# A change to a kernel

A Trainium2 kernel in Tile. Each change is traced through the code before it is run; then its result is given, and at the end why.

## The inputs

From the reference program:

~~~python
D_MODEL = 1024
BATCH = 1
SEQ = 512
DEPTH = 1
N_MIXERS = 4
CHUNK = 64
CONV_K = 5
PLE_DIM = 256
GDN_QK_HEADS = 8
GDN_V_HEADS = 16
GDN_HEAD_DIM = 128
GDN_KEY_WIDTH = GDN_QK_HEADS * GDN_HEAD_DIM
GDN_VAL_WIDTH = GDN_V_HEADS * GDN_HEAD_DIM
GDN_CONV_CH = 2 * GDN_KEY_WIDTH + GDN_VAL_WIDTH
GDN_IN = GDN_CONV_CH + GDN_VAL_WIDTH + 4 * GDN_V_HEADS
M2_D_INNER = 2 * D_MODEL
M2_HEAD_DIM = 64
M2_HEADS = M2_D_INNER // M2_HEAD_DIM
M2_GROUPS = 4
M2_HEADS_PER_GROUP = M2_HEADS // M2_GROUPS
M2_STATE = 128
M2_CONV_CH = M2_D_INNER + 2 * M2_GROUPS * M2_STATE
M2_IN = M2_D_INNER + M2_CONV_CH + 2 * M2_HEADS
HG_EXPAND = 128
HG_HEADS = D_MODEL // HG_EXPAND
HG_WIDTH = HG_HEADS * HG_EXPAND
HG_IN = 5 * HG_WIDTH
GLA_HEADS = 4
GLA_KEY_WIDTH = D_MODEL // 2
GLA_VAL_WIDTH = D_MODEL
GLA_K = GLA_KEY_WIDTH // GLA_HEADS
GLA_V = GLA_VAL_WIDTH // GLA_HEADS
GLA_GATE_RANK = 16
GLA_GATE_TEMP = 16.0
GLA_IN = 2 * GLA_KEY_WIDTH + 2 * GLA_VAL_WIDTH + 2 * GLA_GATE_RANK
~~~

The reference program's inputs, by name, type and shape:

~~~text
x: float32 [1, 512, 1024]
p: float32 [1, 1, 512, 256]
gdn_w_in: float32 [1, 1024, 6208]
gdn_conv_w: float32 [1, 5, 4096]
gdn_a_log: float32 [1, 2, 16]
gdn_dt_bias: float32 [1, 2, 16]
gdn_norm_w: float32 [1, 128]
gdn_w_out: float32 [1, 2048, 1024]
m2_w_in: float32 [0, 1024, 5184]
m2_conv_w: float32 [0, 5, 3072]
m2_conv_b: float32 [0, 3072]
m2_a_log: float32 [0, 2, 32]
m2_dt_bias: float32 [0, 2, 32]
m2_d: float32 [0, 32]
m2_norm_w: float32 [0, 2048]
m2_w_out: float32 [0, 2048, 1024]
hg_w_in: float32 [0, 1024, 5120]
hg_lb_logits: float32 [1, 1024]
hg_norm_w: float32 [0, 128]
hg_w_out: float32 [0, 1024, 1024]
gla_w_in: float32 [0, 1024, 3104]
gla_w_gk: float32 [0, 2, 16, 512]
gla_b_gk: float32 [0, 2, 512]
gla_norm_w: float32 [0, 256]
gla_w_out: float32 [0, 1024, 1024]
ln_g: float32 [1, 2, 1024]
ln_b: float32 [1, 2, 1024]
moe_w_group: float32 [1, 1024, 4]
moe_b_group: float32 [1, 4]
moe_w_router: float32 [1, 1024, 32]
moe_b_router: float32 [1, 32]
moe_w_gate: float32 [1, 4, 8, 1024, 256]
moe_w_up: float32 [1, 4, 8, 1024, 256]
moe_w_down: float32 [1, 4, 8, 256, 1024]
pe_w_gate: float32 [1, 1024, 1024]
pe_w_proj: float32 [1, 256, 1024]
~~~

## The kernel

This version passes the check below. Parts that the changes do not touch are left out, as marked.

~~~python
from contextlib import ExitStack
import concourse.bass as bass
import concourse.tile as tile
from concourse import mybir
from concourse._compat import with_exitstack
F32 = mybir.dt.float32
F32R = mybir.dt.float32r
BF16 = mybir.dt.bfloat16
I32 = mybir.dt.int32
AF = mybir.ActivationFunctionType
OP = mybir.AluOpType
AX = mybir.AxisListType
PSUM = bass.MemoryType.PSUM
P = 128
S = 512
D = 1024
KT = 8
NC_ = 4
NH = 16
NP = 8
ALPHA = 2.0 ** 0.25
EPS = 1e-6
LN_EPS = 1e-5
NEG = -1.0e30
VS = 2
RA = 8
RB = 4
WS = 3
@with_exitstack
def program(ctx: ExitStack, tc: tile.TileContext, a: dict, out: bass.AP, dbg=None):
    nc = tc.nc
    V, A, G, T = nc.vector, nc.scalar, nc.gpsimd, nc.tensor
    consts = ctx.enter_context(tc.tile_pool(name="consts", bufs=1, side="left"))
    psum = ctx.enter_context(tc.tile_pool(name="psum", bufs=2, space=PSUM))
    cst = consts.tile([P, 6, P], F32, name="cst")
    nc.sync.dma_start(cst, a["cst"])
    ident, UI, US, LI, LS, ones = (cst[:, i, :] for i in range(6))
    cvw = consts.tile([P, 32, 5], F32, name="cvw")
    nc.sync.dma_start(cvw, a["conv_w"])
    gdnv = consts.tile([P, 2, 32], F32, name="gdnv")
    nc.sync.dma_start(gdnv[:, 0], a["a_log"].to_broadcast([P, 32]))
    nc.sync.dma_start(gdnv[:, 1], a["dt_bias"].to_broadcast([P, 32]))
    nw = consts.tile([P, 1], F32, name="nw")
    nc.sync.dma_start(nw, a["norm_w"])
    negm = consts.tile([P, 2, P], F32, name="negm")
# ... lines 46 to 48 left out
    big = tl.enter_context(tc.tile_pool(name="big", bufs=1, side="left"))
    wp = tl.enter_context(tc.tile_pool(name="wp", bufs=4, side="left"))
    hd = tr.enter_context(tc.tile_pool(name="hd", bufs=4, side="right"))
    wk = tr.enter_context(tc.tile_pool(name="wk", bufs=2, side="right"))
    dramp = ctx.enter_context(tc.tile_pool(name="dramp", bufs=1, space=bass.MemoryType.DRAM))
    xh = big.tile([P, KT, S], F32R, name="xh")
    xl = big.tile([P, KT, S], F32R, name="xl")
    wab = big.tile([P, KT, 64], F32, name="wab")
    nc.sync.dma_start(wab, a["w_ab"])
    pab = psum.tile([P, NC_, 64], F32, name="pmisc")
    for kt in range(KT):
        xr = wk.tile([P, S], F32, name="cv", bufs=2)
# ... lines 61 to 66 left out
    sm = tr.enter_context(tc.tile_pool(name="sm", bufs=1, side="right"))
    def sq(n, shape=(P, NC_, 32)):
        return sm.tile(list(shape), F32, name=n)
# ... lines 70 to 73 left out
    V.tensor_scalar(beta, beta, 1.0, None, op0=OP.add)
    V.reciprocal(beta, beta)
    tmp4 = wk.tile([P, 4, NC_, 32], F32, name="cv")
    e1, u1, d1, m1 = (tmp4[:, i] for i in range(4))
    A.activation(e1, ax, AF.Abs)
    A.activation(e1, e1, AF.Exp, scale=-1.0)
    V.tensor_scalar(u1, e1, 1.0, None, op0=OP.add)
# ... lines 81 to 83 left out
    V.tensor_scalar(m1, d1, 0.0, None, op0=OP.is_equal)
# ... lines 85 to 89 left out
    V.tensor_scalar(ax, ax, 0.0, None, op0=OP.max)
# ... lines 91 to 98 left out
    pg = psum.tile([P, 3, NC_, 32], F32, name="pmisc")
# ... lines 100 to 104 left out
    gc = sq("gc")
    V.tensor_copy(gc, pg[:, 0])
    ngc = sq("ngc")
    V.tensor_scalar(ngc, gc, -1.0, None, op0=OP.mult)
    ptg = psum.tile([32, NC_, P], F32, name="pmisc")
    for c in range(NC_):
        T.transpose(ptg[:, c], gc[:, c], ident)
    gcT = sm.tile([32, NC_, P], F32, name="gcT")
    V.tensor_copy(gcT, ptg)
    gcd = dramp.tile([32, NC_, P], F32, name="gcd")
    nc.sync.dma_start(gcd, gcT)
    A.activation(egc, pg[:, 0], AF.Exp)
    A.activation(egr, pg[:, 1], AF.Exp)
    A.activation(egl, pg[:, 2], AF.Exp)
    V.tensor_scalar(negc, egc, -1.0, None, op0=OP.mult)
    nq2 = sq("nq2", (P, NC_, NP))
    nk2 = sq("nk2", (P, NC_, NP))
    rk2 = sq("rk2", (P, NC_, NP))
    nk = sq("nk", (P, NC_, NP))
    sc = sq("sc")
    scd = sq("scd")
    mark = {}
    def after(ins, gate):
        if gate is not None:
            tc.add_manual_dep(ins.ins, gate.ins.name, mybir.DependencyInfo(
                mybir.DependencyClass.NoSync, mybir.DependencyReason.DATA), reason="order")
    def project(src, parts, gate=None):
        ps = psum.tile([P, S], F32, name="pin")
        nk_ = len(parts)
        for k0 in range(0, nk_, 4):
            wr = wp.tile([P, 4, P], F32, name="wr", bufs=2)
            nc.sync.dma_start(wr, src[:, k0:k0 + 4])
            wh = wp.tile([P, 4, P], F32R, name="wh")
            A.activation(wh, wr, AF.Copy)
            wl = wp.tile([P, 4, P], F32R, name="wl")
# ... lines 140 to 150 left out
    def inproj(m, gate=None):
        return project(a["w_in"][m], xparts, gate)
    def conv_silu(ps, m, dst):
        y = wk.tile([P, S], F32, name="cv")
        A.activation(y, ps, AF.Copy, scale=cvw[:, m, 2:3])
        for j, (lo, hi) in ((0, (2, 512)), (1, (1, 512)), (3, (0, 511)), (4, (0, 510))):
            V.scalar_tensor_tensor(y[:, lo:hi], ps[:, lo + j - 2:hi + j - 2], cvw[:, m, j:j + 1],
                                   y[:, lo:hi], op0=OP.mult, op1=OP.add)
        A.activation(dst, y, AF.Silu)
    kcm, qcm, ktm, nv, kk, kq = {}, {}, {}, {}, {}, {}
    def do_k(p, gate=None):
        ps = inproj(8 + p, gate)
        kcm[p] = hd.tile([P, S], F32, name="kcm")
        conv_silu(ps, 8 + p, kcm[p])
        pt = psum.tile([P, NC_, P], F32, name="pmisc")
        for c in range(NC_):
            T.transpose(pt[:, c], kcm[p][:, c * P:(c + 1) * P], ident)
        ktm[p] = hd.tile([P, NC_, P], F32, name="ktm")
        A.activation(ktm[p], pt, AF.Copy)
        scr = wk.tile([P, P], F32, name="scr")
# ... lines 171 to 173 left out
        pk = psum.tile([P, NC_, P], F32, name="pmisc")
# ... lines 175 to 177 left out
        kk[p] = hd.tile([P, NC_, P], F32, name="kk", bufs=2)
        A.activation(kk[p], pk, AF.Copy)
    def do_q(p, gate=None):
        ps = inproj(p, gate)
        qcm[p] = hd.tile([P, S], F32, name="qcm")
        conv_silu(ps, p, qcm[p])
        pt = psum.tile([P, NC_, P], F32, name="pmisc")
        for c in range(NC_):
            T.transpose(pt[:, c], qcm[p][:, c * P:(c + 1) * P], ident)
        scr = wk.tile([P, P], F32, name="scr")
        for c in range(NC_):
            A.activation(scr, pt[:, c], AF.Square, accum_out=nq2[:, c, p:p + 1])
        pk = psum.tile([P, NC_, P], F32, name="pmisc")
        for c in range(NC_):
            T.matmul(pk[:, c], kcm[p][:, c * P:(c + 1) * P], qcm[p][:, c * P:(c + 1) * P],
                     start=(c == 0), stop=True, skip_group_check=True)
        kq[p] = hd.tile([P, NC_, P], F32, name="kq", bufs=2)
        A.activation(kq[p], pk, AF.Copy)
    def do_v(h, gate=None):
        ps = inproj(16 + h, gate)
        vc = wk.tile([P, S], F32, name="vc", bufs=1)
        conv_silu(ps, 16 + h, vc)
        pt = psum.tile([P, NC_, P], F32, name="pmisc")
        for c in range(NC_):
            T.transpose(pt[:, c], vc[:, c * P:(c + 1) * P], ident)
        if h % 2 == 0:
            nv[h // 2] = hd.tile([P, NC_, 2, P], F32, name="nv", bufs=3)
        V.tensor_tensor(nv[h // 2][:, :, h % 2], pt,
                        nk[:, :, h // 2:h // 2 + 1].to_broadcast([P, NC_, P]), op=OP.mult)
    def norms(qt):
        ps = slice(2 * qt, 2 * qt + 2)
        V.tensor_scalar(nk2[:, :, ps], nk2[:, :, ps], EPS, None, op0=OP.add)
        V.reciprocal(rk2[:, :, ps], nk2[:, :, ps])
        A.activation(nk[:, :, ps], nk2[:, :, ps], AF.Sqrt)
        for d in range(2):
            for e in range(2):
                hs = slice(16 * d + 4 * qt + e, 16 * d + 4 * qt + 4, 2)
                V.tensor_mul(sc[:, :, hs], beta[:, :, hs], rk2[:, :, ps])
                V.tensor_mul(scd[:, :, hs], sc[:, :, hs], egr[:, :, hs])
    def batch(qt):
        E, AT = {}, {}
        for d in range(2):
            E[d] = ab_pool.tile([P, 16, P], F32, name="E")
            AT[d] = ab_pool.tile([P, 16, P], F32, name="AT")
            u0 = 16 * d + 4 * qt
            for c in range(NC_):
                dc = wk.tile([P, 4, P], F32, name="dc", bufs=3)
                nc.sync.dma_start(dc, gcd[u0:u0 + 4, c, :][None].to_broadcast([P, 4, P]))
                G.tensor_tensor(dc, dc, negm[:, d:d + 1].to_broadcast([P, 4, P]), op=OP.add)
                for u in range(4):
                    A.activation(dc[:, u], dc[:, u], AF.Exp, bias=ngc[:, c, u0 + u:u0 + u + 1])
                for pl in range(2):
                    p = 2 * qt + pl
                    V.tensor_tensor(AT[d][:, 4 * c + 2 * pl:4 * c + 2 * pl + 2], dc[:, 2 * pl:2 * pl + 2],
                                    kq[p][:, c:c + 1].to_broadcast([P, 2, P]), op=OP.mult)
                    for e in range(2):
                        hh = 16 * d + 2 * p + e
                        V.scalar_tensor_tensor(E[d][:, 4 * c + 2 * pl + e], dc[:, 2 * pl + e],
                                               sc[:, c, hh:hh + 1], kk[p][:, c], op0=OP.mult, op1=OP.mult)
        def diag(f):
            for d in range(2):
                for b in range(4):
                    q = 2 * d + b // 2
                    f(d, b, slice(32 * b, 32 * b + 32), slice(32 * q, 32 * q + 32),
                      slice(16 * (b % 2), 16 * (b % 2) + 16))
        Nc = sol.tile([P, 32, 32], F32, name="NE")
        diag(lambda d, b, s, q, u: A.activation(Nc[q, u], E[d][s, :, s], AF.Copy, scale=-1.0))
        X = sol.tile([P, 32, 32], F32, name="YT")
        tmp = sol.tile([P, 16 * 16], F32, name="tmp")
        Ni = Nc.rearrange("p u i -> p i u")
        V.transpose(X[:64], Ni[:64])
        V.transpose(X[64:].rearrange("p a b -> p b a"), Ni[64:])
# ... lines 250 to 256 left out
        Ec = sol.tile([P, 32, 32], F32, name="NE")
        Tc = sol.tile([P, 32, 32], F32, name="Tc")
# ... lines 259 to 264 left out
        T32 = sol.tile([P, 16, 32], F32, name="T32")
        T64 = sol.tile([P, 16, 64], F32, name="T64")
        def back(d, b, s, q, u):
            A.activation(E[d][s, :, s], Ec[q, u], AF.Copy)
            if b % 2 == d:
                V.tensor_copy(T32[s], Tc[q, u])
            if b // 2 == d:
                o = 32 * (b % 2)
                V.tensor_copy(T64[s, :, o:o + 32], Tc[q, u])
                if b % 2 == d:
                    G.memset(T64[s, :, 32 - o:64 - o], 0.0)
        diag(back)
        return E, AT, T32, T64
    def merge(qt, d, Ed, T32, T64):
        def blocks(b):
            f, s = (2 * b, 2 * b + 1) if d == 0 else (2 * b + 1, 2 * b)
            return slice(32 * f, 32 * f + 32), slice(32 * s, 32 * s + 32)
        pq = psum.tile([P, 16, 32], F32, name="ps1")
        Q = wk.tile([P, 16, 32], F32, name="Q")
        for u in range(16):
            for b in range(2):
                f, s = blocks(b)
                i = T.matmul(pq[s, u], Ed[f, u, s], T32[f, u], start=True, stop=True, skip_group_check=True)
                mark.setdefault(("m", qt), i)
        for b in range(2):
            f, s = blocks(b)
            A.activation(Q[s], pq[s], AF.Copy, scale=-1.0)
        pe = psum.tile([P, 16, 32], F32, name="ps2")
        for u in range(16):
            for b in range(2):
                f, s = blocks(b)
                T.matmul(pe[f, u], Q[s, u], Ed[s, u, s], start=True, stop=True, skip_group_check=True)
                if b == d:
                    T.matmul(pe[s, u], Ed[s, u, s], Q[s, u], start=True, stop=True, skip_group_check=True)
        for b in range(2):
            f, s = blocks(b)
            A.activation(Ed[f, :, s], pe[f], AF.Copy)
            if b == d:
                o = f.start % 64
                V.tensor_copy(T64[s, :, o:o + 32], pe[s])
        f, s = (slice(0, 64), slice(64, 128)) if d == 0 else (slice(64, 128), slice(0, 64))
        for n in range(2):
            us = slice(8 * n, 8 * n + 8)
            pq = psum.tile([P, 8, 64], F32, name="ps1")
            Q = wk.tile([P, 8, 64], F32, name="Q")
            for u in range(8):
                T.matmul(pq[s, u], Ed[f, 8 * n + u, s], T64[f, 8 * n + u], start=True, stop=True,
                         skip_group_check=True)
            A.activation(Q[s], pq[s], AF.Copy, scale=-1.0)
            pe = psum.tile([P, 8, 64], F32, name="ps2")
            for u in range(8):
                T.matmul(pe[f, u], Q[s, u], Ed[s, 8 * n + u, s], start=True, stop=True,
                         skip_group_check=True)
            A.activation(Ed[f, us, s], pe[f], AF.Copy)
    oacc = {}
    def scan(qt, E, AT):
        st = {}
        for pl in range(2):
            oacc[2 * qt + pl] = hd.tile([P, NC_, 2, P], F32, name="oacc", bufs=2)
        for n in range(NC_):
            last = n == NC_ - 1
            for pl in range(2):
                for d in range(2):
                    c = n if d == 0 else NC_ - 1 - n
                    fresh = n < 2
                    p = 2 * qt + pl
                    h0 = 16 * d + 2 * p
                    cs = slice(c * P, (c + 1) * P)
                    us = 4 * c + 2 * pl
                    oa = oacc[p][:, c]
                    if n:
                        p1 = psum.tile([P, 2, 2, P], F32, name="ps1")
                        T.matmul(p1[:, 0], kcm[p][:, cs], st[p, d], start=True, stop=True, skip_group_check=True)
                        T.matmul(p1[:, 1], qcm[p][:, cs], st[p, d], start=True, stop=True, skip_group_check=True)
                        r = wk.tile([P, 2, P], F32, name="r", bufs=3)
                        for e in range(2):
                            V.scalar_tensor_tensor(r[:, e], p1[:, 0, e], negc[:, c, h0 + e:h0 + e + 1],
                                                   nv[p][:, c, e], op0=OP.mult, op1=OP.add)
                        for e in range(2):
                            ec = egc[:, c, h0 + e:h0 + e + 1]
                            if fresh:
                                A.activation(oa[:, e], p1[:, 1, e], AF.Copy, scale=ec)
                            else:
                                V.scalar_tensor_tensor(oa[:, e], p1[:, 1, e], ec, oa[:, e], op0=OP.mult, op1=OP.add)
                    else:
                        r = nv[p][:, c]
                    p2 = psum.tile([P, 2, P], F32, name="ps2")
                    for e in range(2):
                        T.matmul(p2[:, e], E[d][:, us + e], r[:, e], start=True, stop=True, skip_group_check=True)
                    w = wk.tile([P, 2, P], F32, name="w", bufs=3)
                    wd = wk.tile([P, 2, P], F32, name="wd", bufs=3)
                    if not last:
                        V.tensor_tensor(wd, p2, scd[:, c, h0:h0 + 2, None].to_broadcast([P, 2, P]), op=OP.mult)
                    for e in range(2):
                        A.activation(w[:, e], p2[:, e], AF.Copy, scale=sc[:, c, h0 + e:h0 + e + 1])
                    if not last:
                        p4 = psum.tile([P, 2, P], F32, name="ps2")
                        T.matmul(p4, ktm[p][:, c], wd, start=True, stop=True)
                        s2 = wk.tile([P, 2, P], F32, name="st", bufs=6)
                        if n:
                            for e in range(2):
                                V.scalar_tensor_tensor(s2[:, e], st[p, d][:, e], egl[:, c, h0 + e:h0 + e + 1],
                                                       p4[:, e], op0=OP.mult, op1=OP.add)
                        else:
                            A.activation(s2, p4, AF.Copy)
                        st[p, d] = s2
                    p3 = psum.tile([P, 2, P], F32, name="ps1")
                    for e in range(2):
                        mark["s", qt] = T.matmul(p3[:, e], AT[d][:, us + e], w[:, e], start=True, stop=True,
                                                 skip_group_check=True)
                    if n == 0:
                        A.activation(oa, p3, AF.Copy)
                    else:
                        V.tensor_add(oa, p3, oa)
    ozd = dramp
    z_dram = [ozd.tile([P, S], F32, name=f"zd{h}") for h in range(NH)]
    oz_dram = [ozd.tile([P, S], F32, name=f"ozd{h}") for h in range(NH)]
    def finish(p, sink=None):
        oa = oacc[p]
        ms = wk.tile([P, NC_, 2], F32, name="ms")
        scr = wk.tile([P, P], F32, name="scr")
        for c in range(NC_):
            for e in range(2):
                V.scalar_tensor_tensor(scr, oa[:, c, e], 1.0, oa[:, c, e], op0=OP.mult, op1=OP.mult,
                                       accum_out=ms[:, c, e:e + 1])
        rq2 = wk.tile([P, NC_, 1], F32, name="rq2")
        V.tensor_scalar(rq2[:, :, 0], nq2[:, :, p], EPS, 1.0 * P, op0=OP.add, op1=OP.mult)
        V.reciprocal(rq2, rq2)
        f = wk.tile([P, NC_, 2], F32, name="ff")
        V.scalar_tensor_tensor(f, ms, 1.0 / P, rq2.to_broadcast([P, NC_, 2]), op0=OP.mult, op1=OP.mult)
        V.tensor_scalar(f, f, EPS, None, op0=OP.add)
        V.reciprocal(f, f)
        V.tensor_tensor(f, f, rq2.to_broadcast([P, NC_, 2]), op=OP.mult)
        A.activation(f, f, AF.Sqrt)
        for e in range(2):
            h = 2 * p + e
            pt = psum.tile([P, NC_, P], F32, name="pmisc")
            for c in range(NC_):
                A.activation(oa[:, c, e], oa[:, c, e], AF.Copy, scale=f[:, c, e:e + 1])
                T.transpose(pt[:, c], oa[:, c, e], ident)
            zs = wk.tile([P, S], F32, name="zs")
            nc.sync.dma_start(zs, z_dram[h])
            V.scalar_tensor_tensor(zs, pt.rearrange("p c t -> p (c t)"), nw, zs, op0=OP.mult, op1=OP.mult)
            if sink is None:
                nc.sync.dma_start(oz_dram[h], zs)
            else:
                oh, ol = sink[e]
                A.activation(oh, zs, AF.Copy)
                V.tensor_tensor(ol, zs, oh.bitcast(F32), op=OP.subtract)
    def do_z(h, gate=None):
        ps = inproj(32 + h, gate)
        zs = wk.tile([P, S], F32, name="zs")
        A.activation(zs, ps, AF.Silu)
        nc.sync.dma_start(z_dram[h], zs)
    ab_pool = tl.enter_context(tc.tile_pool(name="ab_pool", bufs=2, side="left"))
    sol = tl.enter_context(tc.tile_pool(name="sol", bufs=1, side="left"))
    def products(qt, gate=None):
        for p in (2 * qt, 2 * qt + 1):
            do_k(p, gate)
            do_q(p, gate)
        norms(qt)
    products(0)
    zt = list(range(NH))
    xacc_d = dramp.tile([P, NC_, D], F32, name="xacc")
    for qt in range(4):
        E, AT, T32, T64 = batch(qt)
        if qt:
            for p in (2 * qt - 2, 2 * qt - 1):
                finish(p)
        for h in range(4 * qt, 4 * qt + 4):
            do_v(h)
        for d in range(2):
            merge(qt, d, E[d], T32, T64)
        scan(qt, E, AT)
        if qt < 3:
            products(qt + 1)
        for h in zt[:4]:
            do_z(h)
        zt = zt[4:]
        if qt == 3:
            oh8 = big.tile([P, KT, S], F32R, name="xh")
            ol8 = big.tile([P, KT, S], F32R, name="xl")
            ov = [(oh8[:, h], ol8[:, h]) for h in range(8)]
            for n in ("kcm", "qcm", "ktm"):
                ov.append(tuple(hd.tile([P, S], F32R, name=n) for _ in range(2)))
            o2 = hd.tile([P, 2, S], F32R, name="nv", bufs=3)
            ov.append((o2[:, 0], o2[:, 1]))
            for h, (oh, ol) in enumerate(ov):
                o = wk.tile([P, S], F32, name="zs")
# ... lines 454 to 456 left out
            for m in range(8):
                ps = project(a["w_out"][m], ov)
                yc = wk.tile([P, S], F32, name="cv")
                A.activation(yc, ps, AF.Copy)
                pt = psum.tile([P, NC_, P], F32, name="pin")
                for c in range(NC_):
                    T.transpose(pt[:, c], yc[:, c * P:(c + 1) * P], ident)
                xm = wk.tile([P, NC_, P], F32, name="zs")
# ... lines 465 to 468 left out
    per = ctx.enter_context(tc.tile_pool(name="per", bufs=1, side="left", reuse_waits="tile"))
    e0, e1 = ExitStack(), ExitStack()
    p0 = e0.enter_context(tc.tile_pool(name="p0", bufs=1, side="left", reuse_waits="tile"))
    p1 = e1.enter_context(tc.tile_pool(name="p1", bufs=1, side="left", reuse_waits="tile"))
    x1h = per.tile([P, NC_, D], F32R, name="x1h")
    x1l = per.tile([P, NC_, D], F32R, name="x1l")
    ROW = per.tile([P, 272], F32, name="ROW")
    nc.sync.dma_start(ROW, a["rows"].to_broadcast([P, 272]))
    DESC, Q1, IO256 = ROW[:, 0:8], ROW[:, 8:16], ROW[:, 16:272]
    VAL = per.tile([P, 8, 3], F32, name="VAL")
    nc.sync.dma_start(VAL, a["val"])
    x1 = p0.tile([P, NC_, D], F32, name="x1")
    nc.sync.dma_start(x1, xacc_d)
    oh4 = p1.tile([P, 4, S], F32R, name="oh4")
    ol4 = p1.tile([P, 4, S], F32R, name="ol4")
    woh = p1.tile([P, 4, D], F32R, name="woh")
    wol = p1.tile([P, 4, D], F32R, name="wol")
    for h in range(4):
        wr = p1.tile([P, D], F32, name="wor")
# ... lines 488 to 494 left out
    ringA = rA.enter_context(tc.tile_pool(name="ringA", bufs=RA, side="right", reuse_waits="tile"))
    rts = ExitStack()
    rt = rts.enter_context(tc.tile_pool(name="rt", bufs=1, side="right", reuse_waits="tile"))
    x1d = dramp.tile([S, D], F32, name="x1d")
    yd = dramp.tile([2 * S, D], F32, name="yd")
    def layernorm(dst, src, gb, pool):
        bs = pool.tile([P, 2, 6], F32, name="bs", bufs=2)
        for j in range(2):
            V.bn_stats(bs[:, j], src[:, j * 512:(j + 1) * 512])
        mv = pool.tile([P, 2], F32, name="mv", bufs=2)
        V.bn_aggr(mv, bs)
        rs = pool.tile([P, 2], F32, name="rs", bufs=2)
# ... lines 507 to 513 left out
    rx = rxs.enter_context(tc.tile_pool(name="rx", bufs=1, side="right", reuse_waits="tile"))
    lng = rx.tile([P, 2, D], F32, name="lng")
    nc.sync.dma_start(lng, a["ln"][:, 0:2].to_broadcast([P, 2, D]))
    wr = rx.tile([P, KT, 36], F32, name="wr")
    nc.sync.dma_start(wr, a["w_rt"])
    br = rt.tile([P, 1, 36], F32, name="br")
    nc.sync.dma_start(br, a["b_rt"].to_broadcast([P, 1, 36]))
    plg = psum.tile([P, NC_, 36], F32, name="ps2")
    for i, c in enumerate((1, 2, 0, 3)):
        ps = [psum.tile([P, 512], F32, name="ps1" if i % 2 else "pin") for _ in range(2)]
# ... lines 524 to 531 left out
        xT = rx.tile([P, KT, P], F32, name="xT", bufs=2)
        for n in range(2):
            pt = psum.tile([P, 4, P], F32, name="pmisc")
# ... lines 535 to 548 left out
    def rtile(shape, name, dt=F32, pool=None):
        return (pool or rt).tile([P] + list(shape), dt, name=name)
    lg = rtile((NC_, 36), "lg")
    V.tensor_tensor(lg, plg, br.to_broadcast([P, NC_, 36]), op=OP.add)
    gl = lg[:, :, 0:4]
    elog = lg[:, :, 4:36].rearrange("p c (g e) -> p c e g", g=4)
    IO32 = IO256[:, 0:32]
    def first_max(src, n, nm):
        mx = rtile((NC_, 1), "mx" + nm)
        V.tensor_reduce(mx[:, :, 0], src, axis=AX.X, op=OP.max)
        oh = rtile((NC_, n), "oh" + nm)
        V.tensor_tensor(oh, src, mx.to_broadcast([P, NC_, n]), op=OP.is_equal)
        V.tensor_tensor(oh, oh, DESC[:, None, 8 - n:8].to_broadcast([P, NC_, n]), op=OP.mult)
        km = rtile((NC_, 1), "km" + nm)
        V.tensor_reduce(km[:, :, 0], oh, axis=AX.X, op=OP.max)
        V.tensor_tensor(oh, oh, km.to_broadcast([P, NC_, n]), op=OP.is_equal)
        return mx, oh
# ... lines 566 to 569 left out
    V.tensor_reduce(el, et, axis=AX.X, op=OP.add)
# ... lines 571 to 573 left out
    OH = rtile((2, NC_, 32), "OH")
# ... lines 575 to 583 left out
    prk = psum.tile([P, NC_ + 1, 32], F32, name="ps2")
# ... lines 585 to 587 left out
        for cc in range(c):
# ... lines 589 to 594 left out
    V.tensor_scalar(ci, ci, 5, None, op0=OP.arith_shift_right)
# ... lines 596 to 600 left out
    def of_token(tab, nm, tmp):
        r = rtile((2, NC_), nm)
        V.tensor_tensor(tmp, OH, tab[:, None].to_broadcast([P, 2, NC_, 32]), op=OP.mult)
        V.tensor_reduce(r, tmp, axis=AX.X, op=OP.add)
        return r
# ... lines 606 to 628 left out
    V.scalar_tensor_tensor(sel, b_, 3.0, tpre, op0=OP.add, op1=OP.add)
    dsel = rtile((2, NC_), "dsel")
    V.tensor_sub(dsel, tg, sel)
    V.scalar_tensor_tensor(dsel, b_, 0.0, dsel, op0=OP.is_equal, op1=OP.mult)
    V.tensor_add(sel, sel, dsel)
    main = rtile((2, NC_), "main")
    V.tensor_scalar(main, sel, 8.0, None, op0=OP.is_lt)
    sl = rtile((2, NC_), "sl")
    V.scalar_tensor_tensor(sl, sel, 32.0, u_, op0=OP.mult, op1=OP.add)
    gid = rtile((2, NC_), "gid")
    V.scalar_tensor_tensor(gid, tq, 256.0, sl, op0=OP.mult, op1=OP.add)
    V.scalar_tensor_tensor(gid, gid, 1.0, main, op0=OP.add, op1=OP.mult)
    sq_ = per.tile([P, 8, 8], F32, name="sq_")
# ... lines 642 to 648 left out
    V.tensor_reduce(jr, jf, axis=AX.X, op=OP.add)
    jsel = per.tile([P, 8, 4], I32, name="jsel")
# ... lines 651 to 653 left out
    V.tensor_tensor(ge, gl, gm.to_broadcast([P, NC_, 4]), op=OP.subtract)
# ... lines 655 to 661 left out
    V.scalar_tensor_tensor(den, e2, 1.0, gp, op0=OP.add, op1=OP.mult)
    V.reciprocal(cw[:, 0], den[:, :, 0])
    V.tensor_mul(cw[:, 1], cw[:, 0], e2[:, :, 0])
    def table(hot, cols, nm):
# ... lines 666 to 668 left out
        ip = psum.tile([P, 3, 16], F32, name="ps2")
# ... lines 670 to 675 left out
        if nm == "o":
            gi = per.tile([P, 16], I32, name="gidx")
# ... lines 678 to 681 left out
        V.scalar_tensor_tensor(gf, yf, 1.0e5, gf, op0=OP.mult, op1=OP.add)
        yi = per.tile([P, 16], I32, name="yidx" + nm)
        V.tensor_scalar(yi, gf, -512.0, None, op0=OP.add)
        return (gi if nm == "o" else None), yi
    def flat(t):
        return t.rearrange("p k c -> p (k c)")
    def table_main():
        sec = rtile((2, NC_), "sec")
        V.tensor_scalar(sec, sel, 4.0, None, op0=OP.is_ge)
# ... lines 691 to 693 left out
        V.scalar_tensor_tensor(col, tq, 2.0, sec, op0=OP.mult, op1=OP.add)
        V.scalar_tensor_tensor(col, col, 1.0, main, op0=OP.add, op1=OP.mult)
# ... lines 696 to 703 left out
    NL = 16
    def table_over():
        lim = rtile((1, 32), "lim")
        V.tensor_scalar(lim, pre, -32.0, 160.0, op0=OP.mult, op1=OP.add)
        V.tensor_scalar(lim, lim, 32.0, None, op0=OP.max)
# ... lines 709 to 711 left out
        V.tensor_scalar(nbi, nb, 0.0, 127.0, op0=OP.max, op1=OP.add)
        V.tensor_scalar(nbi, nbi, 7, None, op0=OP.arith_shift_right)
# ... lines 714 to 724 left out
        ntot = per.tile([P, 1], I32, name="ntot")
# ... lines 726 to 733 left out
        V.tensor_reduce(ef, le, axis=AX.X, op=OP.add)
        ei = rtile((NL,), "ei", I32)
        V.tensor_copy(ei, ef)
        elist = per.tile([P, 2, NL], I32, name="elist")
# ... lines 738 to 757 left out
    pj_d = dramp.tile([P, NC_, D], F32, name="pjd")
    with tc.tile_pool(name="pjp", bufs=1, side="left", reuse_waits="tile") as pjp:
        pT = pjp.tile([P, 2, S], F32, name="pT")
        nc.sync.dma_start(pT, a["pT"])
        wpj = pjp.tile([P, 2, D], F32, name="wpj")
        nc.sync.dma_start(wpj, a["pe_p"])
        for c in range(NC_):
            pj = pjp.tile([P, D], F32, name="pj", bufs=2)
            for n in range(2):
                ps = psum.tile([P, 512], F32, name="pin")
# ... lines 768 to 774 left out
    ringB = t2.enter_context(tc.tile_pool(name="ringB", bufs=RB, side="left", reuse_waits="tile"))
    ek = t2.enter_context(tc.tile_pool(name="ek", bufs=2, side="left", reuse_waits="tile"))
    ET = mybir.EngineType
    ROLE = (ET.DVE, ET.DVE, ET.DVE, ET.Activation)
    def select(q):
        At = ek.tile([P, NC_, 256], F32R, name="At", bufs=1)
        for c in range(NC_):
            a0 = ek.tile([P, 256], F32, name="a0", bufs=1)
            V.tensor_scalar(a0, IO256, sq_[:, q, c:c + 1], None, op0=OP.is_equal)
            V.scalar_tensor_tensor(At[:, c], IO256, sq_[:, q, 4 + c:5 + c], a0, op0=OP.is_equal, op1=OP.add)
        xgT = ek.tile([P, KT, 256], F32, name="xgT")
        for k2 in range(4):
            pt = psum.tile([P, 2, 256], F32, name="pmisc")
# ... lines 788 to 795 left out
    def stage(w, js):
        ws = ek.tile([P, 4, 512], F32, name="ws", bufs=WS)
        for p in range(4):
            src = w[:, bass.ds(js[p], 1)]
            if ROLE[p] == ET.DVE:
                V.tensor_copy(ws[:, p:p + 1], src)
            else:
                A.activation(ws[:, p:p + 1], src, AF.Copy)
        return ws
    def quad(ps, l, w, first, last):
        for j in range(4):
            T.matmul(ps[32 * j:32 * j + 32], l[:, 32 * j:32 * j + 32], w[:, j], start=first, stop=last,
                     skip_group_check=True)
    def hidden(pg, pool):
        h = pool.tile([P, 256], F32, name="h")
        A.activation(h, pg[:, 0:256], AF.Silu)
        V.tensor_mul(h, h, pg[:, 256:512])
        pt = psum.tile([P, 2, P], F32, name="pmisc")
        for f in range(2):
            T.transpose(pt[:, f], h[:, f * P:(f + 1) * P], ident)
        hT = pool.tile([P, 2, P], F32, name="hT", bufs=4)
        V.tensor_copy(hT, pt)
        return hT
    def scatter(y, iy):
        nc.gpsimd.indirect_dma_start(out=yd[:, :], out_offset=bass.IndirectOffsetOnAxis(ap=iy, axis=0),
                                     in_=y, in_offset=None, bounds_check=2 * S - 1, oob_is_err=False)
    xgT = select(0)
    yidx = table_main()
    for q in range(8):
        js = [nc.values_load(jsel[0:1, q, p:p + 1], engines=[ROLE[p]], min_val=0, max_val=3) for p in range(4)]
        pg = [psum.tile([P, 512], F32, name="ps1" if q % 2 else "pin") for _ in range(2)]
        for kt in range(KT):
            w = ringA.tile([P, 4, 512], F32, name="w")
# ... lines 829 to 837 left out
        y = [ek.tile([P, D], F32, name="y", bufs=2) for _ in range(2)]
        for n in range(2):
            py = [psum.tile([P, 512], F32, name="ps2") for _ in range(2)]
            for f in range(2):
                w = ringB.tile([P, 4, 512], F32, name="w")
# ... lines 843 to 850 left out
    pw = ctx.enter_context(tc.tile_pool(name="pw", bufs=1, side="right", reuse_waits="tile"))
    wgh = pw.tile([P, KT, D], F32R, name="wgh")
    wgl = pw.tile([P, KT, D], F32R, name="wgl")
    for kt in range(KT):
        w = pw.tile([P, D], F32, name="wgr", bufs=2)
# ... lines 856 to 859 left out
    with tc.tile_pool(name="ovp", bufs=2, side="left", reuse_waits="tile") as vp:
        nv_ = nc.values_load(ntot[0:1, 0:1], min_val=0, max_val=NL)
        with tc.For_i(0, nv_, 1) as i:
            q = nc.values_load(elist[0:1, 0, bass.ds(i, 1)], min_val=0, max_val=7)
            j = nc.values_load(elist[0:1, 1, bass.ds(i, 1)], min_val=0, max_val=3)
            ii = vp.tile([P, 2], I32, name="ii", bufs=1)
            V.tensor_copy(ii[:, 0:1], gidx[:, bass.ds(i, 1)])
            V.tensor_copy(ii[:, 1:2], oidx[:, bass.ds(i, 1)])
            xg = vp.tile([P, D], F32, name="xg", bufs=1)
            nc.gpsimd.indirect_dma_start(out=xg, out_offset=None, in_=x1d[:, :],
                                         in_offset=bass.IndirectOffsetOnAxis(ap=ii[:, 0:1], axis=0))
            xgT = vp.tile([P, KT, P], F32, name="xgT", bufs=1)
            for n in range(2):
                pt = psum.tile([P, 4, P], F32, name="pmisc")
# ... lines 874 to 876 left out
            pg = psum.tile([P, 512], F32, name="pin")
            for kt in range(KT):
                w = vp.tile([P, 1, 512], F32, name="w", bufs=4)
# ... lines 880 to 882 left out
            y = vp.tile([P, D], F32, name="y", bufs=1)
            for n in range(2):
                py = psum.tile([P, 512], F32, name="ps2")
                for f in range(2):
                    w = vp.tile([P, 1, 512], F32, name="w", bufs=4)
# ... lines 888 to 892 left out
    pp = ctx.enter_context(tc.tile_pool(name="pp", bufs=2, side="left", reuse_waits="tile"))
    lng2 = pp.tile([P, 2, D], F32, name="lng", bufs=1)
    nc.sync.dma_start(lng2, a["ln"][:, 2:4].to_broadcast([P, 2, D]))
    for c in range(NC_):
        xr = pp.tile([P, D], F32, name="xr")
        nc.sync.dma_start(xr, x1d[c * P:(c + 1) * P, :])
        pj = pp.tile([P, D], F32, name="pj")
        nc.sync.dma_start(pj, pj_d[:, c])
        ys = pp.tile([P, 2, D], F32, name="ys")
        for k in range(2):
            nc.sync.dma_start(ys[:, k], yd[k * S + c * P:k * S + (c + 1) * P, :])
        x2 = pp.tile([P, D], F32, name="x2")
        V.tensor_scalar(x2, xr, ALPHA, None, op0=OP.mult)
# ... lines 906 to 908 left out
        xh2 = pp.tile([P, KT, P], F32R, name="xh2")
        xl2 = pp.tile([P, KT, P], F32R, name="xl2")
        for n in range(2):
            pt = psum.tile([P, 4, P], F32, name="pmisc")
# ... lines 913 to 917 left out
        for n in range(2):
            ns = slice(512 * n, 512 * n + 512)
            pg = psum.tile([P, 512], F32, name="pin")
# ... lines 921 to 924 left out
            sg = pp.tile([P, 512], F32, name="sg")
# ... lines 926 to 969 left out
def kernel(**inputs):
    import concourse.bacc as bacc
    from concourse.bass_utils import run_bass_kernel_spmd
    nc = bacc.Bacc("TRN2", target_bir_lowering=False, num_devices=1)
    arrays = {f"in_{k}": v for k, v in host_inputs(inputs).items()}
    aps = {k[3:]: nc.dram_tensor(k, v.shape, mybir.dt.from_np(v.dtype), kind="ExternalInput").ap()
           for k, v in arrays.items()}
    out = nc.dram_tensor("out_0", (S, D), F32, kind="ExternalOutput").ap()
    with tile.TileContext(nc, schedule_with_timeline_sim=True) as tc:
        program(tc, aps, out)
    r = run_bass_kernel_spmd(nc, [arrays], core_ids=[0])
    return r.results[0]["out_0"].reshape(1, S, D)
~~~

## The check

Each version is built for the chip and then run in the instruction-level simulator with its race detector on. The run must end, and the outputs must be finite and agree with the reference within bounds. A version can fail by a data race, a semaphore race, a deadlock, NaN or inf, wrong values, a read of memory that it has not written, or a refusal by the build. The simulator fills memory that was never written with NaN and refuses most reads of bytes that still belong to an earlier tile. Tile gives a tile its slot at its first write; tiles of one tag take their slots in the order in which the code first writes them, while other ready work may be reordered; a deadlock over slots is found when the kernel is built. The race detector takes semaphore waits and drains, with what follows from them, as order. Queue order serves between TensorE's matmuls and transposes, except in the row-tile case below; on another engine it does not order a compute instruction's write after an earlier compute instruction's read, whatever the distance. It also counts as data races, when nothing orders them, two engines on one PSUM bank and 32-partition quadrant, reads included; two matmuls from different row tiles of one tiling mode into one bank and quadrant; and two Pool instructions in which different Q7 cores both read or both write the same 16 partitions, the cores being counted from each operand's start partition. A wait on an engine's compute instruction covers its earlier compute instructions. Most reads of SBUF or PSUM bytes last written under another tensor's name are refused, padding included.

## Change 1, to the kernel above

~~~diff
--- before.py
+++ after.py
@@ -53,7 +53,7 @@
     dramp = ctx.enter_context(tc.tile_pool(name="dramp", bufs=1, space=bass.MemoryType.DRAM))
     xh = big.tile([P, KT, S], F32R, name="xh")
     xl = big.tile([P, KT, S], F32R, name="xl")
-    wab = big.tile([P, KT, 64], F32, name="wab")
+    wab = wp.tile([P, KT, 64], F32, name="wr", bufs=2)
     nc.sync.dma_start(wab, a["w_ab"])
     pab = psum.tile([P, NC_, 64], F32, name="pmisc")
     for kt in range(KT):
@@ -109,7 +109,7 @@
     ptg = psum.tile([32, NC_, P], F32, name="pmisc")
     for c in range(NC_):
         T.transpose(ptg[:, c], gc[:, c], ident)
-    gcT = sm.tile([32, NC_, P], F32, name="gcT")
+    gcT = wk.tile([32, NC_, P], F32, name="cv")
     V.tensor_copy(gcT, ptg)
     gcd = dramp.tile([32, NC_, P], F32, name="gcd")
     nc.sync.dma_start(gcd, gcT)
@@ -117,6 +117,17 @@
     A.activation(egr, pg[:, 1], AF.Exp)
     A.activation(egl, pg[:, 2], AF.Exp)
     V.tensor_scalar(negc, egc, -1.0, None, op0=OP.mult)
+    def diag(f):
+        for d in range(2):
+            for b in range(4):
+                q = 2 * d + b // 2
+                f(d, b % 2, slice(32 * b, 32 * b + 32), slice(32 * q, 32 * q + 32))
+    gcj = sm.tile([P, 16, NC_, 2], F32, name="gcj")
+    diag(lambda d, w, s, q: V.tensor_copy(gcj[q, :, :, w], gc[s, :, 16 * d:16 * d + 16].rearrange("p c h -> p h c")))
+    negb = sm.tile([P, 1, 32], F32, name="negb")
+    for q in range(4):
+        s = slice(32 * q, 32 * q + 32)
+        V.tensor_copy(negb[s, 0], negm[s, q // 2, s])
     nq2 = sq("nq2", (P, NC_, NP))
     nk2 = sq("nk2", (P, NC_, NP))
     rk2 = sq("rk2", (P, NC_, NP))
@@ -214,34 +225,30 @@
                 hs = slice(16 * d + 4 * qt + e, 16 * d + 4 * qt + 4, 2)
                 V.tensor_mul(sc[:, :, hs], beta[:, :, hs], rk2[:, :, ps])
                 V.tensor_mul(scd[:, :, hs], sc[:, :, hs], egr[:, :, hs])
-    def batch(qt):
-        E, AT = {}, {}
-        for d in range(2):
-            E[d] = ab_pool.tile([P, 16, P], F32, name="E")
-            AT[d] = ab_pool.tile([P, 16, P], F32, name="AT")
-            u0 = 16 * d + 4 * qt
-            for c in range(NC_):
-                dc = wk.tile([P, 4, P], F32, name="dc", bufs=3)
-                nc.sync.dma_start(dc, gcd[u0:u0 + 4, c, :][None].to_broadcast([P, 4, P]))
-                G.tensor_tensor(dc, dc, negm[:, d:d + 1].to_broadcast([P, 4, P]), op=OP.add)
-                for u in range(4):
-                    A.activation(dc[:, u], dc[:, u], AF.Exp, bias=ngc[:, c, u0 + u:u0 + u + 1])
-                for pl in range(2):
-                    p = 2 * qt + pl
-                    V.tensor_tensor(AT[d][:, 4 * c + 2 * pl:4 * c + 2 * pl + 2], dc[:, 2 * pl:2 * pl + 2],
-                                    kq[p][:, c:c + 1].to_broadcast([P, 2, P]), op=OP.mult)
-                    for e in range(2):
-                        hh = 16 * d + 2 * p + e
-                        V.scalar_tensor_tensor(E[d][:, 4 * c + 2 * pl + e], dc[:, 2 * pl + e],
-                                               sc[:, c, hh:hh + 1], kk[p][:, c], op0=OP.mult, op1=OP.mult)
-        def diag(f):
-            for d in range(2):
-                for b in range(4):
-                    q = 2 * d + b // 2
-                    f(d, b, slice(32 * b, 32 * b + 32), slice(32 * q, 32 * q + 32),
-                      slice(16 * (b % 2), 16 * (b % 2) + 16))
+    def solve(qt):
         Nc = sol.tile([P, 32, 32], F32, name="NE")
-        diag(lambda d, b, s, q, u: A.activation(Nc[q, u], E[d][s, :, s], AF.Copy, scale=-1.0))
+        for q in range(4):
+            u0, t0 = 16 * (q // 2) + 4 * qt, 64 * (q % 2)
+            nc.sync.dma_start(Nc[32 * q:32 * q + 32].rearrange("p (h c w) i -> p h c (w i)", h=4, c=4),
+                              gcd[u0:u0 + 4, :, t0:t0 + 64][None].to_broadcast([32, 4, NC_, 64]))
+        kkc = sol.tile([P, 2, NC_, 2, 32], F32, name="kkc")
+        nsc = sol.tile([P, 4, NC_, 2], F32, name="nsc")
+        def gather(d, w, s, q):
+            for pl in range(2):
+                G.tensor_copy(kkc[q, pl, :, w], kk[2 * qt + pl][s, :, s])
+            G.tensor_scalar(nsc[q, :, :, w], sc[s, :, 16 * d + 4 * qt:16 * d + 4 * qt + 4]
+                            .rearrange("p c h -> p h c"), -1.0, None, op0=OP.mult)
+        diag(gather)
+        G.tensor_tensor(Nc, Nc, gcj[:, 4 * qt:4 * qt + 4].rearrange("p h c w -> p (h c w)")[:, :, None]
+                        .to_broadcast([P, 32, 32]), op=OP.subtract)
+        G.tensor_tensor(Nc, Nc, negb.to_broadcast([P, 32, 32]), op=OP.add)
+        A.activation(Nc, Nc, AF.Exp)
+        for pl in range(2):
+            N2 = Nc[:, 16 * pl:16 * pl + 16].rearrange("p (e c w) i -> p e (c w i)", e=2, c=4)
+            V.tensor_tensor(N2, N2, kkc[:, pl:pl + 1].rearrange("p o c w i -> p o (c w i)").to_broadcast([P, 2, 256]),
+                            op=OP.mult)
+        V.tensor_tensor(Nc, Nc, nsc.rearrange("p h c w -> p (h c w)")[:, :, None].to_broadcast([P, 32, 32]),
+                        op=OP.mult)
         X = sol.tile([P, 32, 32], F32, name="YT")
         tmp = sol.tile([P, 16 * 16], F32, name="tmp")
         Ni = Nc.rearrange("p u i -> p i u")
@@ -262,66 +269,101 @@
         V.transpose(Ei[64:], Xt[64:])
         V.transpose(Ti[:64], Xt[:64])
         V.transpose(Ti[64:], X[64:])
-        T32 = sol.tile([P, 16, 32], F32, name="T32")
-        T64 = sol.tile([P, 16, 64], F32, name="T64")
-        def back(d, b, s, q, u):
-            A.activation(E[d][s, :, s], Ec[q, u], AF.Copy)
+        T32 = sol.tile([P, NC_, 4, 32], F32, name="T32")
+        T64 = sol.tile([P, NC_, 4, 64], F32, name="T64")
+        def back(d, w, s, q):
+            b = s.start // 32
+            src = Tc[q].rearrange("p (h c w) i -> p w c h i", h=4, c=4)[:, w]
             if b % 2 == d:
-                V.tensor_copy(T32[s], Tc[q, u])
+                V.tensor_copy(T32[s], src)
             if b // 2 == d:
-                o = 32 * (b % 2)
-                V.tensor_copy(T64[s, :, o:o + 32], Tc[q, u])
-                if b % 2 == d:
-                    G.memset(T64[s, :, 32 - o:64 - o], 0.0)
+                o = 32 * w
+                V.tensor_copy(T64[s, :, :, o:o + 32], src)
+                if w == d:
+                    G.memset(T64[s, :, :, 32 - o:64 - o], 0.0)
         diag(back)
-        return E, AT, T32, T64
-    def merge(qt, d, Ed, T32, T64):
-        def blocks(b):
+        return Ec, T32, T64
+    def build(qt, hf, Ec, T32, T64):
+        E = ab_pool.tile([P, 16, P], F32, name="E")
+        AT = ab_pool.tile([P, 16, P], F32, name="AT")
+        c0 = (2 * hf, 2 - 2 * hf)
+        for d in range(2):
+            u0 = 16 * d + 4 * qt
+            for cc in range(2):
+                c = c0[d] + cc
+                dc = wk.tile([P, 4, P], F32, name="dc", bufs=3)
+                nc.sync.dma_start(dc, gcd[u0:u0 + 4, c, :][None].to_broadcast([P, 4, P]))
+                G.tensor_tensor(dc, dc, negm[:, d:d + 1].to_broadcast([P, 4, P]), op=OP.add)
+                for u in range(4):
+                    A.activation(dc[:, u], dc[:, u], AF.Exp, bias=ngc[:, c, u0 + u:u0 + u + 1])
+                for pl in range(2):
+                    p = 2 * qt + pl
+                    k = 8 * d + 4 * cc + 2 * pl
+                    V.tensor_tensor(AT[:, k:k + 2], dc[:, 2 * pl:2 * pl + 2],
+                                    kq[p][:, c:c + 1].to_broadcast([P, 2, P]), op=OP.mult)
+                    for e in range(2):
+                        hh = 16 * d + 2 * p + e
+                        V.scalar_tensor_tensor(E[:, k + e], dc[:, 2 * pl + e],
+                                               sc[:, c, hh:hh + 1], kk[p][:, c], op0=OP.mult, op1=OP.mult)
+        def back(d, w, s, q):
+            src = Ec[q].rearrange("p (h c w) i -> p w c h i", h=4, c=4)[:, w, c0[d]:c0[d] + 2]
+            A.activation(E[s, 8 * d:8 * d + 8, s].rearrange("p (c h) i -> p c h i", c=2), src, AF.Copy)
+        diag(back)
+        def blocks(d, b):
             f, s = (2 * b, 2 * b + 1) if d == 0 else (2 * b + 1, 2 * b)
             return slice(32 * f, 32 * f + 32), slice(32 * s, 32 * s + 32)
         pq = psum.tile([P, 16, 32], F32, name="ps1")
         Q = wk.tile([P, 16, 32], F32, name="Q")
-        for u in range(16):
+        for d in range(2):
+            for u in range(8):
+                for b in range(2):
+                    f, s = blocks(d, b)
+                    T.matmul(pq[s, 8 * d + u], E[f, 8 * d + u, s], T32[f, c0[d] + u // 4, u % 4],
+                             start=True, stop=True, skip_group_check=True)
+        for d in range(2):
+            ds = slice(8 * d, 8 * d + 8)
             for b in range(2):
-                f, s = blocks(b)
-                i = T.matmul(pq[s, u], Ed[f, u, s], T32[f, u], start=True, stop=True, skip_group_check=True)
-                mark.setdefault(("m", qt), i)
-        for b in range(2):
-            f, s = blocks(b)
-            A.activation(Q[s], pq[s], AF.Copy, scale=-1.0)
+                f, s = blocks(d, b)
+                A.activation(Q[s, ds], pq[s, ds], AF.Copy, scale=-1.0)
         pe = psum.tile([P, 16, 32], F32, name="ps2")
-        for u in range(16):
+        for d in range(2):
+            for u in range(8 * d, 8 * d + 8):
+                for b in range(2):
+                    f, s = blocks(d, b)
+                    T.matmul(pe[f, u], Q[s, u], E[s, u, s], start=True, stop=True, skip_group_check=True)
+                    if b == d:
+                        T.matmul(pe[s, u], E[s, u, s], Q[s, u], start=True, stop=True, skip_group_check=True)
+        for d in range(2):
+            ds = slice(8 * d, 8 * d + 8)
             for b in range(2):
-                f, s = blocks(b)
-                T.matmul(pe[f, u], Q[s, u], Ed[s, u, s], start=True, stop=True, skip_group_check=True)
+                f, s = blocks(d, b)
+                A.activation(E[f, ds, s], pe[f, ds], AF.Copy)
                 if b == d:
-                    T.matmul(pe[s, u], Ed[s, u, s], Q[s, u], start=True, stop=True, skip_group_check=True)
-        for b in range(2):
-            f, s = blocks(b)
-            A.activation(Ed[f, :, s], pe[f], AF.Copy)
-            if b == d:
-                o = f.start % 64
-                V.tensor_copy(T64[s, :, o:o + 32], pe[s])
-        f, s = (slice(0, 64), slice(64, 128)) if d == 0 else (slice(64, 128), slice(0, 64))
-        for n in range(2):
-            us = slice(8 * n, 8 * n + 8)
-            pq = psum.tile([P, 8, 64], F32, name="ps1")
-            Q = wk.tile([P, 8, 64], F32, name="Q")
+                    o = f.start % 64
+                    V.tensor_copy(T64[s, c0[d]:c0[d] + 2, :, o:o + 32],
+                                  pe[s, ds].rearrange("p (c h) i -> p c h i", c=2))
+        fs = ((slice(0, 64), slice(64, 128)), (slice(64, 128), slice(0, 64)))
+        pq = psum.tile([P, 8, 64], F32, name="ps1")
+        Q = wk.tile([P, 8, 64], F32, name="Q")
+        for d, (f, s) in enumerate(fs):
             for u in range(8):
-                T.matmul(pq[s, u], Ed[f, 8 * n + u, s], T64[f, 8 * n + u], start=True, stop=True,
+                T.matmul(pq[s, u], E[f, 8 * d + u, s], T64[f, c0[d] + u // 4, u % 4], start=True, stop=True,
                          skip_group_check=True)
-            A.activation(Q[s], pq[s], AF.Copy, scale=-1.0)
-            pe = psum.tile([P, 8, 64], F32, name="ps2")
+        A.activation(Q, pq, AF.Copy, scale=-1.0)
+        pe = psum.tile([P, 8, 64], F32, name="ps2")
+        for d, (f, s) in enumerate(fs):
             for u in range(8):
-                T.matmul(pe[f, u], Q[s, u], Ed[s, 8 * n + u, s], start=True, stop=True,
-                         skip_group_check=True)
-            A.activation(Ed[f, us, s], pe[f], AF.Copy)
+                T.matmul(pe[f, u], Q[s, u], E[s, 8 * d + u, s], start=True, stop=True, skip_group_check=True)
+        for d, (f, s) in enumerate(fs):
+            A.activation(E[f, 8 * d:8 * d + 8, s], pe[f], AF.Copy)
+        return E, AT
     oacc = {}
-    def scan(qt, E, AT):
-        st = {}
-        for pl in range(2):
-            oacc[2 * qt + pl] = hd.tile([P, NC_, 2, P], F32, name="oacc", bufs=2)
-        for n in range(NC_):
+    st = {}
+    def steps(qt, hf, E, AT):
+        if hf == 0:
+            for pl in range(2):
+                oacc[2 * qt + pl] = hd.tile([P, NC_, 2, P], F32, name="oacc", bufs=2)
+        for n in (2 * hf, 2 * hf + 1):
             last = n == NC_ - 1
             for pl in range(2):
                 for d in range(2):
@@ -330,7 +372,7 @@
                     p = 2 * qt + pl
                     h0 = 16 * d + 2 * p
                     cs = slice(c * P, (c + 1) * P)
-                    us = 4 * c + 2 * pl
+                    us = 8 * d + 4 * (c % 2) + 2 * pl
                     oa = oacc[p][:, c]
                     if n:
                         p1 = psum.tile([P, 2, 2, P], F32, name="ps1")
@@ -350,7 +392,7 @@
                         r = nv[p][:, c]
                     p2 = psum.tile([P, 2, P], F32, name="ps2")
                     for e in range(2):
-                        T.matmul(p2[:, e], E[d][:, us + e], r[:, e], start=True, stop=True, skip_group_check=True)
+                        T.matmul(p2[:, e], E[:, us + e], r[:, e], start=True, stop=True, skip_group_check=True)
                     w = wk.tile([P, 2, P], F32, name="w", bufs=3)
                     wd = wk.tile([P, 2, P], F32, name="wd", bufs=3)
                     if not last:
@@ -370,8 +412,7 @@
                         st[p, d] = s2
                     p3 = psum.tile([P, 2, P], F32, name="ps1")
                     for e in range(2):
-                        mark["s", qt] = T.matmul(p3[:, e], AT[d][:, us + e], w[:, e], start=True, stop=True,
-                                                 skip_group_check=True)
+                        T.matmul(p3[:, e], AT[:, us + e], w[:, e], start=True, stop=True, skip_group_check=True)
                     if n == 0:
                         A.activation(oa, p3, AF.Copy)
                     else:
@@ -424,23 +465,26 @@
             do_q(p, gate)
         norms(qt)
     products(0)
-    zt = list(range(NH))
+    sv = solve(0)
+    for h in range(4):
+        do_v(h)
+    eA = build(0, 0, *sv)
     xacc_d = dramp.tile([P, NC_, D], F32, name="xacc")
     for qt in range(4):
-        E, AT, T32, T64 = batch(qt)
-        if qt:
-            for p in (2 * qt - 2, 2 * qt - 1):
+        eB = build(qt, 1, *sv)
+        steps(qt, 0, *eA)
+        if qt < 3:
+            products(qt + 1)
+        steps(qt, 1, *eB)
+        if qt < 3:
+            sv = solve(qt + 1)
+            for h in range(4 * qt + 4, 4 * qt + 8):
+                do_v(h)
+            eA = build(qt + 1, 0, *sv)
+            for p in (2 * qt, 2 * qt + 1):
                 finish(p)
         for h in range(4 * qt, 4 * qt + 4):
-            do_v(h)
-        for d in range(2):
-            merge(qt, d, E[d], T32, T64)
-        scan(qt, E, AT)
-        if qt < 3:
-            products(qt + 1)
-        for h in zt[:4]:
             do_z(h)
-        zt = zt[4:]
         if qt == 3:
             oh8 = big.tile([P, KT, S], F32R, name="xh")
             ol8 = big.tile([P, KT, S], F32R, name="xl")
~~~

### Trace

1. Hunks in the diff's order.
 - `wab` moves from `big` to `wp`, tag `wr`, bufs=2, [P,8,64] F32 = 2048 B.
 - `gcT` moves from `sm` to `wk` tag `cv`, [32,4,128] = 2048 B.
 - New outer `diag`; new `gcj` [P,16,4,2] and `negb` [P,1,32] in `sm`.
 - `batch` becomes `solve` (fills `Nc` from `gcd`, `kkc`, `nsc`) and `build(qt, hf, ...)` (half the chunks of both directions into one `E`/`AT`); `T32`/`T64` take a (c, h) layout.
 - `merge` is folded into `build`; PSUM tags `ps1`, `ps2`.
 - `scan` becomes `steps(qt, hf, E, AT)`, with `us = 8*d + 4*(c%2) + 2*pl`; `mark` entries go.
 - The main loop is reordered: `build`, `steps`, `products`, `solve`, `do_v`, `finish`, `do_z`; `zt` goes.

2. `wab` under `wr`: other `wr` tiles are [P,4,P] F32 = 2048 B, the same size. Two slots; `wab`'s readers are the `pab` matmuls of the left-out lines 61 to 66, traced before any `project`. Slot release follows those readers. `gcT` under `cv`: `tmp4` is also 2048 B, and its `e1`..`m1` views have their printed uses before `gcT`. The only read of `gcT` is the DMA to `gcd`, all of it written by `V.tensor_copy(gcT, ptg)`. Nothing wrong there.

3. Index layout of `solve`. Is `Nc[32q+r, 8h+2c+w, i]` the old diagonal block? The DMA gives `gcd[16*(q//2)+4qt+h, c, 64*(q%2)+32w+i]`. With b = 2*(q%2)+w the column is 32b+i. For q=3, w=1: d=1, b=3, columns 96..127, as in the old `E[d][s, :, s]`. `gcj[q, h, c, w]` holds `gc[32b+r, c, 16d+h]`, and slice `4*qt:4*qt+4` picks the four heads. `negb` takes diagonal block q of `negm[:, q//2]`; a triangular mask has the same diagonal blocks for each b. Lines 46 to 48, which fill `negm`, are left out. Masked entries become exp(about -1e30) = 0, as before. The product with `kkc` and `nsc = -sc` gives -E. `kkc[q, pl, :, w]` is [32,4,32] on both sides. The values match.

4. Operand legality: the Pool gathers read and write SBUF only (`kk`, `sc`, `kkc`, `nsc`), so PSUM is not touched. Views such as `(h c w)` with a broadcast of i are at most three free dims. `A.activation(Q, pq, ...)` reads all 128 partitions: d=0 writes `pq[64:128]`, d=1 writes `pq[0:64]`, each with eight u of 64 columns, so all 2 KiB are written.

5. Pool cores: gather operands start at 32b or 32q, so cores 0 and 1 serve each of them. The next Pool instruction, `G.tensor_tensor(Nc, Nc, gcj...)`, spans 128 partitions, where core 6 serves 96..111. The last gather (d=1, b=3) writes 96..127 of `kkc`/`nsc` with cores 0 and 1. Is there a wait between them? The two share no bytes, so no data dependency orders them in the printed code; other waits placed by the build are not visible. The Trainium skill says, in the GPSIMD Engine Reference, that consecutive Pool instructions are not a barrier between the cores. A race here is possible and stays open.

6. `build` and chunk halves. `c0 = (2*hf, 2-2*hf)`: hf=0 gives d=0 chunks 0,1 and d=1 chunks 2,3. `steps` with hf=0 takes n=0,1, so c=0,1 for d=0 and c=3,2 for d=1. For c=3: `us = 8+4*1+2*pl`, and `build` puts c=3 at cc=1, k = 8+4+2pl. Equal. hf=1: d=1 has c0=0, c=1,0, with k = 8+4*(c%2)+2pl. Equal. `T32[f, c0[d]+u//4, u%4]` agrees with k = 4cc+h. `back` copies `Ec` into `E[s, 8d:8d+8, s]` in order c, h, also equal.

7. PSUM in the first merge product: d=0, b=0 has f=0:32 and s=32:64; d=1, b=0 has f=32:64 and s=0:32. `pq[s]` for d=0 lies in quadrants 1,3 and for d=1 in quadrants 0,2. Row tile is f, column tile s. Quadrant 1 is written from row tile 0 only, quadrant 0 from row tile 1 only. In `pe`, `pe[f]` contracts over s: quadrant 0 for d=0 comes from row tile 1, columns u 0..7. With b == d, `pe[s, u]` for d=0, b=0 writes quadrant 1 from row tile 1; d=1 writes `pe[f]`, f=32:64, from row tile 0. Quadrant 1 of that bank therefore receives matmuls from row tiles 1 and 0. The Trainium skill's PSUM page makes different row tiles in one bank and quadrant a collision.

8. Correction to weigh step 7: is the pair ordered? Printed dependencies for the d=1 matmuls are on `Q[s, 8:16]`, written by ACT after the d=0 parts of `Q`. A wait on ACT orders them after the `pq` matmuls, not after the d=0 `pe` matmuls. So the second suspicion stays possible too, depending on waits that cannot be seen.

9. Slot lifetimes: `kk` and `kq` have two slots, last read in `build(qt, 1)`, which precedes `products(qt+1)`. `NE`, `T32`, `T64` have one slot, last read in `build(qt, 1)`, before `solve(qt+1)`. `kcm`, `qcm`, `ktm` have four slots and two pairs live. `oacc` has two; `finish(2qt)`, `finish(2qt+1)` come before `steps(qt+1, 0)`. `nv` has three; `do_v` for qt+1 follows `steps(qt, 1)`. No slot cycle appears.

10. Main loop, who writes `z_dram` before `finish` reads it? `finish(p)` has `nc.sync.dma_start(zs, z_dram[h])` with h = 2p+e. The only printed writer is `do_z(h)`: `nc.sync.dma_start(z_dram[h], zs)`.
 - Before the change: iteration 0 ran `do_z` for `zt[:4]` = 0..3, and iteration 1 ran `finish(0)`, `finish(1)` with h = 0..3. Write first.
 - After it, qt=0: `finish(p)` for p in (0, 1) reads `z_dram[0]`..`z_dram[3]`, and only afterwards comes `for h in range(4 * qt, 4 * qt + 4): do_z(h)`, which writes 0..3.
 - qt=1: reads 4..7, then writes 4..7. qt=2: reads 8..11, then writes them.
 - qt=3: `finish` is not in the printed loop part; `do_z(12..15)` runs first, and lines 454 to 456 are left out.

11. Could scheduling put the `do_z` store ahead of the load? Dependencies come from trace order, so the load is traced with no writer before it, and the later store is a write after that read. It is held behind the load rather than ahead of it. Each `z_dram[h]` is its own tile `zd{h}` in a bufs=1 DRAM pool, so no earlier writer of those bytes exists. The load takes never-written DRAM on every schedule.

12. Weighing: step 10 is certain: twelve of sixteen heads load `z_dram` before its first write, first at `finish(0)`. Steps 5 and 7 to 8 are possible races that depend on unseen waits. The NaN surfacing is another face of the same fault. The forecast is a read of never-written memory, at the `zs` load from `z_dram[0]`.

Verdict before the run: it reads memory that it has not written, or goes out of bounds (chance of passing: 3 in 100).

### Result

The version produced NaN or inf.

~~~text
NonfiniteError: zd0_233 has 65536 nan elements, 100%
~~~

## Trying a fix

Step 10 found it: `zd0_233` is the DRAM tile `zd0`, and its 65536 elements are the whole [128, 512] of `z_dram[0]`, never written when `finish(0)` loads it. The repair must trace each quarter's `do_z` before its `finish`; one reorder mends all twelve heads.

~~~diff
--- before.py
+++ after.py
@@ -482,8 +482,9 @@
                 do_v(h)
             eA = build(qt + 1, 0, *sv)
+        for h in range(4 * qt, 4 * qt + 4):
+            do_z(h)
+        if qt < 3:
             for p in (2 * qt, 2 * qt + 1):
                 finish(p)
-        for h in range(4 * qt, 4 * qt + 4):
-            do_z(h)
         if qt == 3:
             oh8 = big.tile([P, KT, S], F32R, name="xh")
~~~

Each `z_dram[h]` now has its store traced before its load, and `finish` still precedes the next `steps(qt + 1, 0)`, so the two `oacc` slots suffice. No tile or space total changes. The main risk is a race hidden so far: in `build`, quadrants 1 and 2 of the first `pe` take matmuls from two row tiles each, and the Pool gathers use other cores than the full-width Pool instructions. Chance of passing: 50 in 100.

The patched version failed with a data race.

~~~text
PsumBankConflict: PSUM bank conflict (core 0): PE WRITE(ps2_960) and the earlier PE WRITE(ps2_960) both use PSUM bank 6, partitions 32-63, and nothing orders them: the earlier instruction is PE instruction #385 and engine PE is only synchronized with PE instructions through #362. PSUM collision: two Tensor Engine matmuls from different row tiles (stationary operands at SBUF partitions 32 and 0, tiling mode 32x32) write the same PSUM bank quadrant (partitions 32-63 and 32-63) without ordering. The PE array runs different row tiles of one tiling mode concurrently; on trn2 this is NRT error 1004 (PSUM_COLLISION) at 4 or more fp32 columns per matmul and silently wrong sums at 1-2 columns. Order the two with a semaphore wait, or put them on different banks. (neuron-cc's scheduler fences such pairs, in a pass concourse does not run; Tile serializes the accesses to each PSUM bank.)
[cut]
~~~

### A second try, on top of the first

The NaN is gone, so the first cause held; the suspicion of steps 7 and 8 now shows, and the message is cut. `ps2_960` is the [P, 16, 32] `pe` of `build`. For d=0, b=0, `pe[s, u]` writes partitions 32-63 with its stationary operand at 32; for d=1, b=0, `pe[f, u]` writes 32-63 from partition 0. Quadrant 2 has the same clash from row tiles 3 and 2. The later write knows PE only through #362, while the earlier one is #385: waiting for ACT's d=1 part of `Q` covers the `pq` matmuls alone. Folding both directions into one `pe` set this off. Each direction alone keeps one row tile per quadrant, so it needs its own `pe` bank. The `pq` and the 64-row products also pair each quadrant with one row tile.

~~~diff
--- before.py
+++ after.py
@@ -326,6 +326,6 @@
                 f, s = blocks(d, b)
                 A.activation(Q[s, ds], pq[s, ds], AF.Copy, scale=-1.0)
-        pe = psum.tile([P, 16, 32], F32, name="ps2")
         for d in range(2):
+            pe = psum.tile([P, 16, 32], F32, name="ps2")
             for u in range(8 * d, 8 * d + 8):
                 for b in range(2):
@@ -334,5 +334,4 @@
                     if b == d:
                         T.matmul(pe[s, u], E[s, u, s], Q[s, u], start=True, stop=True, skip_group_check=True)
-        for d in range(2):
             ds = slice(8 * d, 8 * d + 8)
             for b in range(2):
~~~

The two directions take the two `ps2` slots, which are different banks, and each is evacuated before its slot is written again, so row tiles never meet unordered. The early copies into `E` for d=0 touch other units than the d=1 matmuls read. PSUM does not grow and no slot cycle arises, since each tile is written and read within its own pass. The Pool cores of step 5 and whatever the cut hides remain the risk. Chance of passing: 71 in 100.

The patched version passed the check.

The runs confirm the reading before the store and the row-tile clash; the last patch was tested on top of the first, and was not run on a chip. It cures: each direction's `pe` has its own bank. It gives up the shared tile and leaves half of each bank unused. "so it needs its own `pe` bank" is too strong, since the message also offers "a semaphore wait" between the two matmuls.

## Why change 1 failed

The rules come from the check's text: memory never written holds NaN, and queue order does not serve between two matmuls from different row tiles of one tiling mode into one bank and quadrant.

The passing kernel was protected from the first fault by its lag: `do_z` for heads 0 to 3 ran in iteration 0, `finish` for them in iteration 1. From the second it was protected by `merge`, called once per direction with a `pe` of its own.

A chip would be harmed by the first fault as well (not run): `zs` multiplies the normalised output, so whatever the DRAM held would gate twelve heads.

The trace in hindsight. The forecast was right about the fault that showed first. Step 10 decided it by pairing reader and writer of `z_dram` trip by trip; step 11 added that the trace order binds the store behind the load, and step 12 foresaw NaN as the same fault's face.

The suspicion of steps 7 and 8 was a real second fault, which the NaN hid and the second run reported; step 8 left it open although the printed dependencies gave no order. Step 5's doubt rested on unseen waits; those Pool lines also stand in the patched version, which passed, and that settles it for the checker only.

To carry over. When a loop that lagged its consumer by one iteration is restructured so that producer and consumer fall in the same iteration, list for each DRAM scratch tile its first write and first read in trace order, since a load traced before the store is tied to no writer. When two passes are folded into one PSUM tile, list the row tile of every matmul per bank and quadrant over both passes.
